# A change to a kernel

A Trainium2 kernel in raw Bass. Each change is traced through the code before it is run; then its result is given, and at the end why.

## The inputs

From the reference program:

~~~python
D_MODEL = 1024
BATCH = 1
SEQ = 512
DEPTH = 2
GRID_W = 64
CTX_LEN = 256
HEAD_DIM = 64
N_GROUPS = 4
GROUP_WIDTH = D_MODEL // N_GROUPS
MIX_WIDTH = N_GROUPS * GROUP_WIDTH
N_HEADS = GROUP_WIDTH // HEAD_DIM
N_KV_HEADS = N_HEADS // 2
KV_WIDTH = N_KV_HEADS * HEAD_DIM
WIN = 128
BLOCK = 128
NA_ROWS = 8
NA_COLS = 16
HGRN_CHUNK = 64
D_FF = 256 * ((8 * D_MODEL // 3 + 255) // 256)
CONV_W = 3
ROPE_BASE = 10000.0
ALPHA = (2 * DEPTH) ** 0.25
BETA = (8 * DEPTH) ** -0.25
EPS = 1e-6
IN_SPLIT = (GROUP_WIDTH, KV_WIDTH, KV_WIDTH,
            GROUP_WIDTH, KV_WIDTH, KV_WIDTH,
            GROUP_WIDTH, GROUP_WIDTH, GROUP_WIDTH, GROUP_WIDTH, GROUP_WIDTH,
            GROUP_WIDTH, GROUP_WIDTH, GROUP_WIDTH)
IN_WIDTH = sum(IN_SPLIT)
kernel_name = 'hybrid_parallel_groups_dit_block'
_drawn_inputs = setup_inputs
def setup_inputs(seed: int = 0) -> dict:
    key = jax.random.key(seed)
    ks = jax.random.split(key, 19)
    f32 = jnp.float32
    nrm = lambda k, shape, s: jax.random.normal(k, shape, f32) * s
    return {
        'x': nrm(ks[0], (BATCH, SEQ, D_MODEL), 1.0),
        'c': nrm(ks[1], (BATCH, D_MODEL), 1.0),
        'ctx': nrm(ks[2], (BATCH, CTX_LEN, D_MODEL), 1.0),
        'c_ctx': nrm(ks[3], (D_MODEL,), 1.0),
        'w_mod': nrm(ks[4], (DEPTH, D_MODEL, 6 * D_MODEL), 0.5 * D_MODEL ** -0.5),
        'b_mod': nrm(ks[5], (DEPTH, 6 * D_MODEL), 0.02),
        'w_in': nrm(ks[6], (DEPTH, D_MODEL, IN_WIDTH), D_MODEL ** -0.5),
        'w_out': nrm(ks[7], (DEPTH, MIX_WIDTH, D_MODEL), BETA * MIX_WIDTH ** -0.5),
        'ln_g': 1.0 + nrm(ks[8], (DEPTH, 2, D_MODEL), 0.02),
        'ln_b': nrm(ks[9], (DEPTH, 2, D_MODEL), 0.02),
        'attn_sink': nrm(ks[10], (DEPTH, N_HEADS), 1.0),
        'qk_norm': 1.0 + nrm(ks[11], (DEPTH, 2, HEAD_DIM), 0.02),
        'hgrn_lb_logits': nrm(ks[12], (2, DEPTH, GROUP_WIDTH), 1.0),
        'hgrn_onorm': 1.0 + nrm(ks[13], (DEPTH, GROUP_WIDTH), 0.02),
        'na_rpb': nrm(ks[14], (DEPTH, N_HEADS, 2 * NA_ROWS - 1, 2 * NA_COLS - 1), 0.1),
        'ffn_w_up': nrm(ks[15], (DEPTH, D_MODEL, 2 * D_FF), D_MODEL ** -0.5),
        'ffn_conv_w': nrm(ks[16], (DEPTH, CONV_W, 2 * D_FF), CONV_W ** -0.5),
        'ffn_conv_b': nrm(ks[17], (DEPTH, 2 * D_FF), 0.02),
        'ffn_w_down': nrm(ks[18], (DEPTH, D_FF, D_MODEL), BETA * D_FF ** -0.5),
    }
def setup_inputs(seed=0):
    import zlib
    import numpy as np
    out = dict(_drawn_inputs(seed))
    spreads = {}
    factors = {'ctx': 6.257,
     'c_ctx': 2.754,
     'b_mod': 5.721,
     'attn_sink': 64.0,
     'qk_norm': 8.0,
     'hgrn_lb_logits': 8.0,
     'hgrn_onorm': 47.695,
     'na_rpb': 64.0,
     'ffn_conv_b': 8.0}
    for name, (base, spread) in spreads.items():
        noise = np.random.default_rng([zlib.crc32(name.encode()), seed]).standard_normal(out[name].shape)
        drawn = base * np.exp(spread * noise) if base else spread * noise
        out[name] = jnp.asarray(drawn.astype(out[name].dtype))
    for name, factor in factors.items():
        out[name] = (out[name] * factor).astype(out[name].dtype)
    return out
~~~

## The kernel

This version passes the check below. Parts that the changes do not touch are left out, as marked.

~~~python
import concourse.bass as bass
from concourse import mybir
from contextlib import ExitStack
import math
D_MODEL, SEQ, CTX, DEPTH = 1024, 512, 256, 2
P = 128
KT = D_MODEL // P
TOK = SEQ + CTX
NLT, NCT = SEQ // P, CTX // P
NT = NLT + NCT
HEADS, HD = 4, 64
D_FF = 256 * ((8 * D_MODEL // 3 + 255) // 256)
FT = D_FF // P
ALPHA = (2 * DEPTH) ** 0.25
EPS = 1e-6
SCALE = HD ** -0.5
NEG = -1e30
LEVELS = 7
GRID_W, NA_ROWS, NA_COLS = 64, 8, 16
BIAS_ROWS = 2 * NA_ROWS - 2
SLOT = 2048
RING = 3
ACT_LEVELS = 2
KDN = 4
DN_GROUPS = -(-FT // KDN)
QA, KVA, QB, KVB, QC, IC, FCF, FCB, GC, QD, KD, VD = range(12)
IN_ORDER = (QC, GC, IC, FCF, FCB, QA, KVA, QB, KVB, QD, KD, VD)
FEATURE = (QC, FCF, FCB, QD, KD)
LATENT_ONLY = (QA, QB, QC, GC, QD)
OWN_SLOTS = 9
MOD_FIRST = 8
# ... lines 32 to 42 left out
        nxt = list(range(24)) if l + 1 < DEPTH else []
# ... lines 44 to 51 left out
STREAM = weight_stream()
SLOT_AT = {key: n for n, key in enumerate(STREAM)}
def ring_plan():
    last, count, plan, place = {}, [0] * RING, [], 0
    for n, (kind, l, _, _) in enumerate(STREAM):
        place = (place + 1) % RING
        if place == 0 and (kind in ("up", "down") or (kind == "mod" and l > 0)):
            place = 1
        count[place] += 1
        plan.append((place, count[place], last.get(place)))
        last[place] = n
    return plan
PLAN = ring_plan()
ENTRY = 2 * TOK + 2 * 512
def hybrid_backbone(nc, weights, x, ctx_in, consts, masks, params, bias_d, ln_rows, out):
    f32, u8 = mybir.dt.float32, mybir.dt.uint8
    f32r = mybir.dt.float32r
    ALU, ACT, AX = mybir.AluOpType, mybir.ActivationFunctionType, mybir.AxisListType.X
    stack = ExitStack()
    starts = {}
    def sb(name, cols, dt=f32):
        starts[name] = nc.sbuf_base
        return stack.enter_context(nc.sbuf_tensor(name, [P, cols], dt))
    def sem(name):
        return stack.enter_context(nc.semaphore(name))
    with stack:
        H = sb("H", NT * D_MODEL)
        X = sb("X", KT * TOK)
        U = sb("U", 21504)
        W = sb("W", 9984)
        WR = sb("WR", RING * SLOT)
        CN = sb("CN", 1024)
        MK = sb("MK", 2 * LEVELS * 64, u8)
        PR = sb("PR", 1312)
        MOD = sb("MOD", DEPTH * 96)
        SC = sb("SC", 104)
        ST = sb("ST", 4 * 32 + 64 + 64)
        PS = [stack.enter_context(nc.psum_tensor(f"PS{i}", [P, 1024], f32)) for i in range(4)]
        XH = nc.alloc_sbuf_tensor_at("XH", [P, KT * TOK], f32r, offset=starts["X"])
        XL = nc.alloc_sbuf_tensor_at("XL", [P, KT * TOK], f32r, offset=starts["U"] + 4 * FT * TOK)
        EU = nc.alloc_sbuf_tensor_at("EU", [P, 8 * ENTRY], f32r, offset=starts["U"])
        EW = nc.alloc_sbuf_tensor_at("EW", [P, 2 * ENTRY], f32r, offset=starts["W"] + 4 * 6656)
        WS = nc.alloc_sbuf_tensor_at("WS", [P, 2 * SLOT], f32r, offset=starts["W"] + 4 * 7680)
        def bank(n, cols=512):
            return PS[n // 2][:, (n % 2) * 512:(n % 2) * 512 + cols]
# ... lines 97 to 103 left out
        def uview(at, blocks, cols):
            return U[:, at:at + blocks * cols].rearrange("p (b c) -> p b c", b=blocks)
        cq, ci = uview(0, 2, TOK), uview(1536, NT, 256)
# ... lines 107 to 112 left out
        g3 = uview(0, FT, TOK)
        ident = CN[:, 0:128]
        cosv = CN[:, 128:384].rearrange("p (t d) -> p t d", t=NLT)
        sinv = CN[:, 384:640].rearrange("p (t d) -> p t d", t=NLT)
        amask = CN[:, 640:1024]
        mk4 = MK[:, :].rearrange("p (d m t) -> p d m t", d=2, m=LEVELS)
        cvec = PR[:, 0:16]
        bmod = PR[:, 16:112].rearrange("p (l j) -> p l j", l=DEPTH)
# ... lines 121 to 132 left out
        mhalf = SC[:, 64:64 + 32]
        mod3 = MOD[:, :].rearrange("p (l j v) -> p l j v", l=DEPTH, j=48)
        ring = WR[:, :].rearrange("p (r c) -> p r c", r=RING)
        raw = W[:, 0:1536].rearrange("p (r c) -> p r c", r=3)
        rot = W[:, 1536:3072].rearrange("p (r c) -> p r c", r=3)
        ra = W[:, 3072:3584]
        rb = W[:, 3584:4096]
        rss = W[:, 4096:4112]
        maccs = [W[:, a:a + 1024].rearrange("p (r v c) -> p r v c", r=2, v=2) for a in (5120, 6144)]
        macc_of = lambda mac: maccs[mac > 24 - MOD_FIRST][:, mac % 2]
        EX = [W[:, i * 1152:(i + 1) * 1152].rearrange("p (e t) -> p e t", e=9) for i in range(2)]
        QE = [W[:, 2304 + i * 1024:2304 + (i + 1) * 1024] for i in range(2)]
        QL = [q[:, P:].rearrange("p (m h t) -> p m h t", m=LEVELS, h=2) for q in QE]
        KE = [W[:, 4352 + i * 1024:4352 + (i + 1) * 1024].rearrange("p (e t) -> p e t", e=8) for i in range(2)]
        YB = [W[:, 6400 + i * 256:6400 + (i + 1) * 256] for i in range(2)]
        QK = [W[:, 6912 + i * 128:6912 + (i + 1) * 128] for i in range(2)]
        KB = [W[:, 7424 + i * 128:7424 + (i + 1) * 128] for i in range(4)]
        CB = [W[:, 7936 + i * 128:7936 + (i + 1) * 128] for i in range(2)]
        AT = [[W[:, 8192 + (2 * d + i) * 256:8192 + (2 * d + i + 1) * 256].rearrange("p (h t) -> p h t", h=2)
               for i in range(2)] for d in range(2)]
        SS = W[:, 9216:9728].rearrange("p (d b v) -> p d b v", d=2, b=2)
        KDT = [W[:, 9728 + i * 128:9728 + (i + 1) * 128] for i in range(2)]
        osq = W[:, 0:1536]
        PB = [W[:, i * 768:(i + 1) * 768] for i in range(3)]
        PT = [W[:, 2304 + i * 768:2304 + (i + 1) * 768] for i in range(2)]
        OB = [W[:, 3840 + i * 256:3840 + (i + 1) * 256] for i in range(2)]
# ... lines 159 to 166 left out
        DEC = ST[:, 216:220]
# ... lines 168 to 179 left out
        dve_step = sem("dve_step")
# ... lines 181 to 208 left out
        qe = sem("qe")
        ke = sem("ke")
        maps = sem("maps")
        kdt = sem("kdt")
        kd_in = sem("kd_in")
        atd = sem("atd")
        o_sum = sem("o_sum")
        kv_sum = sem("kv_sum")
# ... lines 217 to 247 left out
        def has_ctx(l):
            return l + 1 < DEPTH
        def tiles(l):
            return NT if has_ctx(l) else NLT
# ... lines 252 to 354 left out
        LAG = 2
# ... lines 356 to 424 left out
        def ga_before(m):
            return sum(4 if has_ctx(l) else 2 for l, _ in res[:m])
        def ro_parts(n):
            return sum(4 if has_ctx(l) else 2 for l in range(n))
        def flat_end(l):
            return [o for o in flat if o.a.l <= l][-1].done
# ... lines 431 to 462 left out
        def split_parts(q, nt):
            e = q.entry
            return (e[:, 0:nt * P], e[:, TOK:TOK + nt * P]), (e[:, 2 * TOK:2 * TOK + 512], e[:, 2 * TOK + 512:])
        def rows_of(q):
            return ring[:, PLAN[SLOT_AT[q.key]][0], (q.k % KDN) * 512:(q.k % KDN) * 512 + 512]
        def before_up(l):
            n = max(n for n in range(SLOT_AT["up", l, 0, 0]) if PLAN[n][0] == 0)
            return release[STREAM[n]]
        def wait_all(eng, *pairs):
            for s, v in pairs:
                if v > 0:
                    eng.wait_ge(s, v)
        def att_end(l):
            return len([a for a in atts if a.l <= l])
        def unit_end(l):
            us = [u for u in units if u.l <= l]
            return len(us), sum(u.out for u in us), sum(u.state for u in us)
        def mods_done(l):
            return 24 * (l + 1)
        def half_slot(u):
            return ring[:, PLAN[SLOT_AT[u.key]][0], :].rearrange("p (k h c) -> p k h c", k=KT, h=2)[:, :, u.half, :]
        def turned(u):
            return PS[1 + u.g % 2][:, LEVELS * P:(LEVELS + 1) * P]
        block = stack.enter_context(nc.Block())
        @block.sync
        def _(sp):
            for dst, src in ((PR[:, 0:1248], params), (CN[:, :], consts), (W[:, 0:2 * LEVELS * 64], masks)):
                sp.dma_start(dst, src).then_inc(consts_in, 16)
            sp.dma_start(h3[:, 0:NLT, :], x.rearrange("(t p) d -> p t d", p=P)).then_inc(h_in, 16)
            sp.dma_start(h3[:, NLT:NT, :], ctx_in.rearrange("(t p) d -> p t d", p=P)).then_inc(h_in, 16)
            for n, key in enumerate(STREAM):
                place, count, before = PLAN[n]
                if before is not None:
                    sp.wait_ge(*release[STREAM[before]])
                if place == 0 and key[1] > 0 and STREAM[before][1] < key[1]:
                    sp.wait_ge(acc_sum, 2 * tiles_before[2 * key[1]])
                half = key[0] == "down" and key[3] == DN_GROUPS - 1 and FT % KDN
                cols = (FT % KDN) * 512 if half else SLOT
                sp.dma_start(ring[:, place, 0:cols], weights[n, :, 0:cols]).then_inc(w_arrived[place], 16)
        @block.tensor
        def _(pe):
            def slot(key):
                place, count, _ = PLAN[SLOT_AT[key]]
                pe.wait_ge(w_arrived[place], 16 * count)
                return ring[:, place, :]
            def mod_products(wk, b):
                for jj in range(2):
                    for k in range(KT):
                        mm = pe.matmul(bank(b)[:, 2 * jj:2 * jj + 2], wk[:, k, jj * P:(jj + 1) * P], scv[:, k, :],
                                       start=(k == 0), stop=(k == KT - 1))
                mm.then_inc(mod_sum, 1)
            def mod_sums(mac, out4):
                pe.wait_ge(mac_done, mac)
                for jj in range(2):
                    for v in range(2):
                        mm = pe.matmul(out4[:, 2 * jj + v:2 * jj + v + 1], macc_of(mac)[:, v, jj * P:(jj + 1) * P], ones,
                                       start=True, stop=True)
                mm.then_inc(mod_sum, 1)
# ... lines 521 to 555 left out
            def projections(l, js):
                for j in js:
# ... lines 558 to 578 left out
                    for q in j.turns:
# ... lines 580 to 584 left out
                        if q.slot in (QA, QB):
                            for g in range(2):
                                for i in range(2):
                                    mm = pe.transpose(tb[:, g * 256 + i * P:g * 256 + (i + 1) * P],
                                                      r3[:, i, g * P:(g + 1) * P], ident)
                        else:
                            for i in range(2):
                                mm = pe.transpose(tb[:, i * P:(i + 1) * P], r3[:, i, 0:P], ident)
                        mm.then_inc(rot_tp, 1)
            def hgrn(l):
                us = units_of[l]
                wait_all(pe, (mod_done, own_of[l][-1].after[1]), (qk_in, max(j.r for j in jobs_of[l] if j.rope) + 1))
                def score_maps(u):
                    par = u.g % 2
                    pe.wait_ge(qe, u.no + 1)
                    pe.wait_ge(zeroed, l + 1)
                    for m in range(LEVELS):
                        mm = pe.matmul(PS[1 + par][:, m * P:(m + 1) * P], KE[par][:, m, :],
                                       QL[par][:, m, :, :].rearrange("p h t -> p (h t)"), start=True, stop=True)
                    mm.then_inc(maps, 1)
                def turn_keys(u):
                    pe.transpose(turned(u), KE[u.g % 2][:, 7, :], ident).then_inc(kdt, 1)
                def outputs(u):
                    vslice = ci[:, u.t, u.b * P:(u.b + 1) * P]
                    if u.out:
                        ob = bank(7)
                        pe.wait_ge(atd, u.no + 1)
                        if u.no >= 1:
                            pe.wait_ge(o_out, u.no)
                        if u.step >= 1:
                            prev = [w for w in us if w.d == u.d and w.b == u.b and w.step == u.step - 1][0]
                            pe.wait_ge(s_new, prev.ns + 1)
                        pe.matmul(ob[:, P:P + 2], QK[u.g % 2], sel, start=True, stop=True)
                        for hh in range(2):
                            oh = ob[:, hh * 64:(hh + 1) * 64]
                            pe.matmul(oh, QE[u.g % 2][:, 0:P], SS[:, u.d, u.b, hh * 64:(hh + 1) * 64],
                                      start=True, stop=False)
                            mm = pe.matmul(oh, AT[u.d][u.no % 2][:, hh, :], vslice[:, hh * 64:(hh + 1) * 64],
                                           start=False, stop=True)
                        mm.then_inc(o_sum, 1)
                    if u.state:
                        pe.wait_ge(kd_in, u.ns + 1)
                        if u.ns >= 1:
                            pe.wait_ge(s_new, u.ns)
                        pe.matmul(bank(6)[:, 0:P], KDT[u.ns % 2], vslice, start=True, stop=True).then_inc(kv_sum, 1)
                for i in range(len(us) + 1):
                    if i < len(us):
                        u = us[i]
                        pe.wait_ge(ke, u.g + 1)
                        if i >= 2:
                            if us[i - 2].out:
                                pe.wait_ge(atd, us[i - 2].no + 1)
                            if us[i - 2].state:
                                pe.wait_ge(kd_in, us[i - 2].ns + 1)
                        if u.out:
                            score_maps(u)
# ... lines 641 to 656 left out
            def attention(l):
# ... lines 658 to 661 left out
                def scores(a):
# ... lines 663 to 671 left out
                    if a.hi > a.lo:
                        pe.matmul(sbk[:, 0:(a.hi - a.lo) * P], q, kk[:, a.lo * P:a.hi * P], start=True, stop=True)
                    pe.matmul(sbk[:, 512:512 + CTX], q, kk[:, SEQ:TOK], start=True, stop=True).then_inc(sc_sum, 1)
                def turn(o):
                    if o.prev:
# ... lines 677 to 688 left out
                def values(a):
                    if a.h == 0 and a.quad - atts_of[l][0].quad >= 2:
                        pe.wait_ge(o_norm, a.quad - 1)
                    last = a.p_items[-1]
                    wait_all(pe, (pt_act, last.done[0]), (pt_dve, last.done[1]))
                    ob = bank(6 + a.quad % 2)[:, a.h * 64:(a.h + 1) * 64]
                    vc = slice(a.h * 64, a.h * 64 + 64) if a.grp == "D" else slice((a.h // 2) * 64, (a.h // 2) * 64 + 64)
                    for i, kt in enumerate(a.keys):
                        mm = pe.matmul(ob, PT[a.g % 2][:, i * P:(i + 1) * P], vv[a.grp][:, kt, vc],
                                       start=(i == 0), stop=(i == len(a.keys) - 1))
                    mm.then_inc(o_pv, 1)
# ... lines 700 to 729 left out
                def product(job, t, q):
                    acts, rows = split_parts(q, tiles(l))
                    for n, (a, b) in enumerate(((0, 0), (0, 1), (1, 0))):
                        mm = pe.matmul(bank((job + 4) % 8), acts[a][:, t * P:(t + 1) * P], rows[b],
                                       start=(q.k == 0 and n == 0), stop=(q.k == total - 1 and n == 2))
                    return mm
                def first_use(job):
                    if 4 <= job < 8:
                        pe.wait_ge(ga_in, ga_before(m + 1))
                    if job >= 8:
                        pe.wait_ge(acc_read, base + job - 8 + 1)
# ... lines 741 to 789 left out
        def _(act):
            steps = [0]
            def step(ins):
                steps[0] += 1
                ins.then_inc(act_step, 1)
                act.wait_ge(act_step, steps[0])
# ... lines 796 to 799 left out
            def modulate_latent(m):
                l, j0, _ = stages[m]
                act.wait_ge(mod_done, MOD_FIRST if m == 0 else mods_done(l))
                for k in range(KT):
                    act.wait_ge(tp_lat, KT * m + k + 1)
                    to = x3[:, k, 0:SEQ]
                    if m % 2:
                        to = xv[:, k % 2, :]
                        if k >= 2:
                            act.wait_ge(x_low, KT * (m // 2) + k - 1)
                    act.activation(to, bank(k % 2), ACT.Identity, bias=mod3[:, l, j0 + k, 0:1],
                                   scale=mod3[:, l, j0 + 8 + k, 0:1]).then_inc(x_lat, 1)
            def take_projections(l, js):
                dest = {QC: lambda a: cq[:, a, :], FCF: lambda a: cz[0][:, a, :], FCB: lambda a: cz[1][:, a, :],
                        QD: lambda a: qT["D"][:, a, :]}
                tok_dest = {IC: ci, GC: cg, VD: vv["D"]}
                for j in js:
                    if j.kind != "mod":
                        act.wait_ge(job_sum, j.sum)
                        ps3 = bank(j.bank).rearrange("p (i c) -> p i c", i=2)
                        if j.slot == KD:
                            lo, hi = (0, SEQ) if j.b == 0 else (SEQ, TOK)
                            act.wait_ge(padded, l + 1)
                            for hh in range(2):
                                rows = slice(64 * hh, 64 * hh + 64)
                                ins = act.activation(kT["D"][rows, 2 * j.a + hh, lo:hi], bank(j.bank)[rows, 0:hi - lo], ACT.Copy)
                        elif j.kind == "feat":
                            lo, hi = (0, SEQ) if j.b == 0 else (SEQ, TOK)
                            func, sc = {QC: (ACT.Silu, 1.0), FCF: (ACT.Exp, -1.0), FCB: (ACT.Exp, -1.0)}.get(
                                j.slot, (ACT.Copy, 1.0))
                            ins = act.activation(dest[j.slot](j.a)[:, lo:hi], bank(j.bank)[:, 0:hi - lo], func, scale=sc)
                        elif j.rope:
                            if j.slot in (KVA, KVB):
                                v = vv["A" if j.slot == KVA else "B"]
                                act.activation(v[:, 2 * j.a:2 * j.a + 2, :], ps3[:, :, P:], ACT.Copy)
                            if j.r >= 3:
                                act.wait_ge(roped, j.r - 2)
                            ins = act.activation(raw[:, j.r % 3, :], bank(j.bank), ACT.Copy)
                        else:
                            ins = act.activation(tok_dest[j.slot][:, 2 * j.a:2 * j.a + 2, :], ps3,
                                                 ACT.Silu if j.slot == GC else ACT.Copy)
                        ins.then_inc(job_act, 1)
                    for q in j.turns:
                        act.wait_ge(rot_tp, q.r + 1)
                        grp = "A" if q.slot in (QA, KVA) else "B"
                        tb = bank(6 + q.r % 2)
                        cols = slice(q.a * 256, q.a * 256 + 256)
                        if q.slot in (QA, QB):
                            ins = act.activation(qT[grp][:, :, cols], tb.rearrange("p (g t) -> p g t", g=2), ACT.Copy)
                        else:
                            act.wait_ge(padded, l + 1)
                            for hh in range(2):
                                rows = slice(64 * hh, 64 * hh + 64)
                                ins = act.activation(kT[grp][rows, hh, cols], tb[rows, 0:256], ACT.Copy)
                        ins.then_inc(qk_in, 1)
            def hgrn(l):
                us = units_of[l]
                act.preload_act_table_set("natural_log_exp_and_others")
                for i in range(-3, len(us)):
                    if 0 <= i + 3 < len(us):
                        u = us[i + 3]
                        act.wait_ge(yk, u.g + 1)
                        act.activation(YB[u.g % 2], YB[u.g % 2], ACT.Ln).then_inc(lnr, 1)
                    if 0 <= i + 2 < len(us):
                        u = us[i + 2]
                        last = (P - 1, 0)[u.d]
                        act.wait_ge(subs, u.g + 1)
                        if u.g >= 2:
                            act.wait_ge(ke, u.g - 1)
                        if u.g >= 2 and units[u.g - 2].out:
                            act.wait_ge(qe, units[u.g - 2].no + 1)
                        if u.ns >= 4:
                            act.wait_ge(s_new, u.ns - 3)
                        E, cb = EX[u.g % 2], CB[u.g % 2]
                        if u.out:
                            for m in range(ACT_LEVELS):
                                w = P >> m
                                for n in range(P // w):
                                    ref = n * w + w // 2 - 1 + u.d
                                    act.activation(E[:, 1 + m, n * w:(n + 1) * w], cb[:, n * w:(n + 1) * w], ACT.Abs,
                                                   bias=cb[:, ref:ref + 1], scale=-1.0)
                            step(act.activation(E[:, 1 + ACT_LEVELS:8, :], E[:, 1 + ACT_LEVELS:8, :], ACT.Abs))
                            act.activation(E[:, 0, :], cb, ACT.Exp)
                            act.activation(E[:, 1:8, :], E[:, 1:8, :], ACT.Exp, scale=-1.0)
                        act.activation(DEC[:, u.g % 4:u.g % 4 + 1], cb[:, last:last + 1], ACT.Exp)
                        act.activation(E[:, 8, :], cb, ACT.Exp, bias=cb[:, last:last + 1], scale=-1.0).then_inc(expd, 1)
                    if i >= 0 and us[i].state:
                        u = us[i]
                        act.wait_ge(kdt, u.ns + 1)
                        if u.ns >= 2:
                            act.wait_ge(kv_sum, u.ns - 1)
                        act.activation(KDT[u.ns % 2], turned(u), ACT.Copy).then_inc(kd_in, 1)
                    take_projections(l, beside.get((l, i - 1), []))
                for i in (len(us) - 1, len(us)):
                    take_projections(l, beside[l, i])
                n = 0
                for b in range(2):
                    for lo, hi in ((0, NLT), (NLT, tiles(l))):
                        if hi > lo:
                            act.wait_ge(ro_tp, ro_parts(l) + n + 1)
                            act.activation(x3[:, 4 + b, lo * P:hi * P], bank(n)[:, 0:(hi - lo) * P],
                                           ACT.Copy).then_inc(ro_in, 1)
                            n += 1
                act.dma_start(biasv, bias_d[l]).then_inc(bias_in, 16)
            def attention(l):
                au = atts_of[l]
                for i in range(len(au) + LAG + 3):
                    if i < len(au):
                        a = au[i]
                        sbk, pb = PS[a.g % 2], PB[a.g % 3]
                        nl = (a.hi - a.lo) * P
                        s4 = stat[:, a.quad % 4]
# ... lines 912 to 925 left out
                    for o in items_at[l, i]:
# ... lines 927 to 930 left out
                        if o.kind == "p":
                            if o.a.g - au[0].g >= 2:
                                act.wait_ge(o_pv, o.a.g - 1)
                            act.activation(PT[o.a.g % 2][:, o.lo * P:o.hi * P], tb[:, 0:(o.hi - o.lo) * P],
                                           ACT.Copy).then_inc(pt_act, 1)
                        else:
                            k0 = {"A": 0, "B": 2, "D": 6}[o.a.grp]
                            act.activation(x3[:, k0:k0 + 2, o.a.t * P:(o.a.t + 1) * P],
                                           tb[:, 0:256].rearrange("p (k t) -> p k t", k=2),
                                           ACT.Copy).then_inc(pt_act, 1)
            def gates(m):
                l, i = res[m]
                base = ga_before(m)
                n = 0
                for v in range(2 if has_ctx(l) else 1):
                    for hf in range(2):
                        act.wait_ge(ga_sum, base + n + 1)
                        if n == 0:
                            act.dma_start(lnp, ln_rows[2 * l + i].partition_broadcast(P)).then_inc(ln_in, 16)
                        act.activation(gav[:, v, hf * 512:(hf + 1) * 512], bank(2 * v + hf), ACT.Copy).then_inc(ga_in, 1)
                        n += 1
                src = (x3, g3)[i]
                if i == 0:
                    wait_all(act, (pt_act, flat_end(l)[0]), (ro_in, ro_parts(l + 1)))
                for q in k_tiles[m]:
# ... lines 956 to 959 left out
                    acts, rows = split_parts(q, tiles(l))
                    act.activation(acts[0], src[:, q.k, 0:tiles(l) * P], ACT.Copy).then_inc(tile_high, 1)
                    act.activation(rows[0], rows_of(q), ACT.Copy).then_inc(tile_high, 1)
            def ffn(l):
                n = TOK if has_ctx(l) else SEQ
                def gate(j):
                    jg = FT * l + j
                    act.wait_ge(conv_done, 2 * jg + 1)
                    if jg >= 2:
                        act.wait_ge(hid_ready, jg - 1)
                    act.activation(sl[jg % 2][:, 0:n], at[jg % 2][:, 0:n], ACT.Silu).then_inc(gate_ready, 1)
                act.wait_ge(*before_up(l))
                real = [u for u in ups_of[l] if u.kind == "up"]
                def high_part(u):
                    if u.half == 0:
                        act.wait_ge(w_arrived[PLAN[SLOT_AT[u.key]][0]], 16 * PLAN[SLOT_AT[u.key]][1])
                    if u.c >= 2:
                        act.wait_ge(up_sum, u.c - 1)
                    act.activation(ws5[:, u.c % 2, 0], half_slot(u), ACT.Copy).then_inc(w_high, 1)
                high_part(real[0])
                high_part(real[1])
# ... lines 981 to 1008 left out
        def _(dve):
            steps = [0]
            def mark(ins):
                steps[0] += 1
                ins.then_inc(dve_step, 1)
            def step(ins):
                mark(ins)
                dve.wait_ge(dve_step, steps[0])
# ... lines 1017 to 1054 left out
            step(dve.tensor_copy(MK[:, :], W[:, 0:2 * LEVELS * 64]))
            def mod_out(l, i, src):
                b = bmod[:, l, 2 * i:2 * i + 2].unsqueeze(2).broadcast_to([P, 2, 2])
                o = mod3[:, l, 2 * i:2 * i + 2, :]
                s3 = src[:, 0:4].rearrange("p (j v) -> p j v", j=2)
                if 4 <= i < 8 or 16 <= i < 20:
                    step(dve.tensor_tensor(o, s3, b, ALU.add))
                    dve.tensor_scalar(o, o, 1.0, None, ALU.add).then_inc(mod_done, 1)
                else:
                    dve.tensor_tensor(o, s3, b, ALU.add).then_inc(mod_done, 1)
# ... lines 1065 to 1087 left out
            def rotate(j):
# ... lines 1089 to 1135 left out
                for i in range(2):
# ... lines 1137 to 1146 left out
                    for f in range(2):
                        ins = dve.tensor_tensor(b5[:, :, :, f, :], s5[:, :, :, 1 - f, :],
                                                t5[:, :, f, :].unsqueeze(1).broadcast_to([P, heads, 2, HD // 4]), ALU.mult)
                        mark(ins)
                dve.wait_ge(dve_step, steps[0])
# ... lines 1152 to 1163 left out
                    elif j.is_e:
                        lo, hi = (0, SEQ) if j.b == 0 else (SEQ, TOK)
                        d = 0 if j.slot == FCF else 1
                        z = cz[d][:, j.a, lo:hi]
                        e = 2 * d + j.a
                        dve.wait_ge(job_act, j.after[0])
                        step(dve.tensor_scalar(z, z, 1.0, None, ALU.add))
                        step(dve.reciprocal(z, z))
                        dve.tensor_scalar(z, z, oml4[:, l, e:e + 1], lb4[:, l, e:e + 1], ALU.mult,
                                          ALU.add).then_inc(e_in, 1)
                    elif j.rope:
                        rotate(j)
            def later(a, u, w):
                return a.rearrange("p (n f t) -> p n f t", f=2, t=w)[:, :, 1 - u.d, :]
            def hgrn(l):
                us = units_of[l]
                dve.wait_ge(rot_tp, max(j.r for j in jobs_of[l] if j.rope) + 1)
                step(dve.memset(W[:, 2304:4352], 0.0))
                dve.memset(W[:, 8192:9728], 0.0).then_inc(zeroed, 1)
                dve.wait_ge(zeroed, l + 1)
                for i in range(-2, len(us) + 1):
                    if 0 <= i + 2 < len(us):
                        u = us[i + 2]
                        E, cb, ln = EX[u.g % 2], CB[u.g % 2], YB[u.g % 2]
                        dve.wait_ge(lnr, u.g + 1)
                        if u.g >= 2:
                            dve.wait_ge(expd, u.g - 1)
                            dve.wait_ge(ke, u.g - 1)
                            dve.wait_ge(subs, u.g)
                            if units[u.g - 2].out:
                                dve.wait_ge(qe, units[u.g - 2].no + 1)
                        r = slice(None, None, 1 - 2 * u.d)
                        scan = dve.tensor_tensor_scan(cb[:, r], ln[:, 0:P][:, r], ln[:, P:2 * P][:, r], 0.0,
                                                      ALU.add, ALU.add)
                        if not u.out:
                            scan.then_inc(subs, 1)
                        else:
                            step(scan)
                            for m in range(ACT_LEVELS, LEVELS):
                                half = P >> (m + 1)
                                ref = half - 1 + u.d
                                c3 = cb.rearrange("p (n w) -> p n w", w=2 * half)
                                ins = dve.tensor_tensor(E[:, 1 + m, :].rearrange("p (n w) -> p n w", w=2 * half), c3,
                                                        c3[:, :, ref:ref + 1].broadcast_to([P, P // (2 * half), 2 * half]),
                                                        ALU.subtract)
                            ins.then_inc(subs, 1)
                    nxt = us[i + 1] if 0 <= i + 1 < len(us) and us[i + 1].out else None
                    cur = us[i] if 0 <= i < len(us) and us[i].out else None
                    if nxt:
                        u = nxt
                        dve.wait_ge(expd, u.g + 1)
                        if u.no >= 2:
                            dve.wait_ge(o_sum, u.no - 1)
                        dve.tensor_tensor(QE[u.g % 2][:, 0:P], EX[u.g % 2][:, 0, :], cq[:, u.b, u.t * P:(u.t + 1) * P],
                                          ALU.mult)
                    if cur:
                        u = cur
                        if u.no >= 2:
                            dve.wait_ge(o_sum, u.no - 1)
                        dve.wait_ge(maps, u.no + 1)
                        maps4 = PS[1 + u.g % 2][:, 0:LEVELS * P].rearrange("p (m h c) -> p m h c", m=LEVELS, h=2)
                    for m in range(LEVELS):
                        w = P >> (m + 1)
                        if nxt:
                            for hh in range(2):
                                rows = slice(64 * hh, 64 * hh + 64)
                                ins = dve.tensor_tensor(
                                    QL[nxt.g % 2][rows, m, hh, :].rearrange("p (n t) -> p n t", t=w),
                                    later(EX[nxt.g % 2][rows, 1 + m, :], nxt, w),
                                    later(cq[rows, nxt.b, nxt.t * P:(nxt.t + 1) * P], nxt, w), ALU.mult)
                            if m == LEVELS - 1:
                                ins.then_inc(qe, 1)
                        if cur:
                            if m >= 1:
                                dve.wait_ge(dve_step, steps[0])
                            if (m + 1) * P > 512 >= m * P and u.state:
                                dve.wait_ge(kd_in, u.ns + 1)
                            dst = AT[u.d][u.no % 2].rearrange("p h (n f t) -> p h n f t", f=2, t=w)[:, :, :, 1 - u.d, :]
                            src = maps4[:, m, :, :].rearrange("p h (n t) -> p h n t", t=w)
                            msk = mk4[:, u.d, m, :].rearrange("p (n t) -> p n t", t=w).unsqueeze(1)
                            ins = dve.copy_predicated(dst, msk.broadcast_to([P, 2, 64 // w, w]), src)
                            if m < LEVELS - 1:
                                mark(ins)
                            else:
                                ins.then_inc(atd, 1)
                    if cur:
                        dve.wait_ge(atd, u.no + 1)
                    if i >= 1:
                        u = us[i - 1]
                        if u.out:
                            dve.wait_ge(o_sum, u.no + 1)
# ... lines 1255 to 1259 left out
                            if u.d == 1:
                                step(dve.tensor_tensor(o, base, o, ALU.add))
                                base = o
                            for hh in range(2):
                                c = slice(64 * hh, 64 * hh + 64)
                                ins = dve.scalar_tensor_tensor(o[:, c], ci[:, u.t, u.b * P + 64 * hh:u.b * P + 64 * hh + 64],
                                                               ob[:, P + hh:P + hh + 1], base[:, c], ALU.mult, ALU.add)
                            ins.then_inc(o_out, 1)
                        if u.state:
                            dve.wait_ge(kv_sum, u.ns + 1)
                            if u.ns >= 1:
                                dve.wait_ge(s_new, u.ns)
                            for hh in range(2):
                                rows, cols = slice(64 * hh, 64 * hh + 64), slice(64 * hh, 64 * hh + 64)
                                s = SS[rows, u.d, u.b, cols]
                                ins = dve.scalar_tensor_tensor(s, s, DEC[rows, u.g % 4:u.g % 4 + 1], bank(6)[rows, cols],
                                                               ALU.mult, ALU.add)
# ... lines 1277 to 1367 left out
                def normalise(t):
                    b = bnb[:, (tb + t) % 3, :]
                    dve.wait_ge(rstd_ready, tb + t + 1)
                    step(dve.scalar_tensor_tensor(h3[:, t, :], h3[:, t, :], b[:, 12:13], lnp[:, 0:1024], ALU.subtract,
                                                  ALU.mult))
                    dve.scalar_tensor_tensor(h3[:, t, :], h3[:, t, :], b[:, 14:15], lnp[:, 1024:2048], ALU.mult,
                                             ALU.add).then_inc(ln_done, 1)
                def low_parts(qs):
                    for q in qs:
                        dve.wait_ge(tile_high, 2 * q.q + 1)
                        high, low = split_parts(q, nt)[0]
                        dve.tensor_tensor(low, (x3, g3)[i][:, q.k, 0:nt * P], high, ALU.subtract).then_inc(acts_low, 1)
# ... lines 1380 to 1444 left out
        def _(pool):
            steps = [0]
            def step(ins):
                steps[0] += 1
                ins.then_inc(pool_step, 1)
                pool.wait_ge(pool_step, steps[0])
            roots = [0]
            pool.wait_ge(halves, 1)
            def head_roots(l):
                for j in jobs_of[l]:
                    if j.rope and j.slot in (QB, KVB):
                        heads = 4 if j.slot == QB else 2
                        pool.wait_ge(ss_ready, roots[0] + 1)
                        for i in range(2):
                            ins = pool.tensor_tensor(rss[:, 8 + 4 * i:8 + 4 * i + heads], rss[:, 4 * i:4 * i + heads],
                                                     mhalf[:, 0:heads], ALU.pow)
                        ins.then_inc(root_ready, 1)
                        roots[0] += 1
            def hgrn(l):
                us = units_of[l]
                pool.wait_ge(e_in, e_end[l])
                for i in range(-3, len(us)):
                    if 0 <= i + 3 < len(us):
                        u = us[i + 3]
                        f = cz[u.d][:, u.b, u.t * P:(u.t + 1) * P]
                        y = YB[u.g % 2]
                        if u.g >= 2:
                            pool.wait_ge(subs, u.g - 1)
                        if u.g >= 4:
                            pool.wait_ge(ke, u.g - 3)
                        pool.tensor_scalar(y[:, 0:P], f, 2.0 ** -60, None, ALU.max)
                        step(pool.tensor_scalar(y[:, P:2 * P], f, 2.0 ** -60, 2.0 ** 60, ALU.min, ALU.mult))
                        pool.tensor_scalar(y[:, P:2 * P], y[:, P:2 * P], 2.0 ** -63, None, ALU.max)
                        pool.tensor_scalar(KB[u.g % 4], f, -1.0, 1.0, ALU.mult, ALU.add).then_inc(yk, 1)
                    if 0 <= i + 1 < len(us):
                        u = us[i + 1]
                        pool.wait_ge(expd, u.g + 1)
                        pool.wait_ge(yk, u.g + 1)
                        if u.g >= 2:
                            w = units[u.g - 2]
                            if w.out:
                                pool.wait_ge(o_sum, w.no + 1)
                            if w.state:
                                pool.wait_ge(kdt, w.ns + 1)
                        lo = 0 if u.out else 7
                        if u.out:
                            pool.tensor_tensor(QK[u.g % 2], cq[:, u.b, u.t * P:(u.t + 1) * P], KB[u.g % 4], ALU.mult)
                        pool.tensor_tensor(KE[u.g % 2][:, lo:8, :], EX[u.g % 2][:, 1 + lo:9, :],
                                           KB[u.g % 4].unsqueeze(1).broadcast_to([P, 8 - lo, P]), ALU.mult).then_inc(ke, 1)
                n = 2 * tiles(l) * 2
                pool.wait_ge(ro_sq, l + 1)
                step(pool.tensor_scalar(ross[:, 0:n], ross[:, 0:n], 1.0 / HD, EPS, ALU.mult, ALU.add))
                pool.tensor_tensor(ross[:, 0:n], ross[:, 0:n], mhalf[:, 0:n], ALU.pow).then_inc(ro_rstd, 1)
            def layer_norm(m):
                l, i = res[m]
                nt, tb = tiles(l), tiles_before[m]
                for q in k_tiles[m]:
                    pool.wait_ge(tile_high, 2 * q.q + 2)
                    high, low = split_parts(q, nt)[1]
                    pool.tensor_tensor(low, rows_of(q), high, ALU.subtract).then_inc(rows_low, 1)
                for t in range(nt):
                    b = bnb[:, (tb + t) % 3, :]
                    pool.wait_ge(bn_ready, tb + t + 1)
                    step(pool.tensor_scalar(b[:, 14:15], b[:, 13:14], EPS, None, ALU.add))
                    pool.tensor_tensor(b[:, 14:15], b[:, 14:15], mhalf[:, 0:1], ALU.pow).then_inc(rstd_ready, 1)
# ... lines 1510 to 1517 left out
                def low_part(u):
                    pool.wait_ge(w_high, u.c + 1)
                    pool.tensor_tensor(ws5[:, u.c % 2, 1], half_slot(u), ws5[:, u.c % 2, 0],
                                       ALU.subtract).then_inc(w_low, 1)
# ... lines 1522 to 1530 left out
            def pad_keys(l):
                if l:
                    pool.wait_ge(acc_sum, 2 * tiles_before[2 * l])
                    pool.wait_ge(rstd_ready, tiles_before[2 * l])
                for g in "ABD":
                    for hh in range(2):
                        ins = pool.memset(kT[g][64 * (1 - hh):64 * (1 - hh) + 64, hh::2, :], 0.0)
                ins.then_inc(padded, 1)
# ... lines 1539 to 1556 left out
    rows = lambda a: a.reshape(NLT, P, HD).transpose(1, 0, 2).reshape(P, -1)
# ... lines 1558 to 1568 left out
def kernel(x, c, ctx, c_ctx, w_mod, b_mod, w_in, w_out, ln_g, ln_b, attn_sink, qk_norm, hgrn_lb_logits,
# ... lines 1570 to 1573 left out
    A = np.asarray
# ... lines 1575 to 1610 left out
    aps = [nc.dram_tensor(f"in_{k}", v.shape, mybir.dt.from_np(v.dtype), kind="ExternalInput").ap()
           for k, v in arrays.items()]
    out = nc.dram_tensor("out_h", (SEQ, D_MODEL), mybir.dt.float32, kind="ExternalOutput").ap()
# ... lines 1614 to 1617 left out
~~~

## The check

Each version is built for the chip and then run in the instruction-level simulator with its race detector on. The run must end, and the outputs must be finite and agree with the reference within bounds. A version can fail by a data race, a semaphore race, a deadlock, NaN or inf, wrong values, a read of memory that it has not written, or a refusal by the build. The simulator fills memory that was never written with NaN and refuses most reads of bytes that still belong to an earlier tile.

## Change 1, to the kernel above

~~~diff
--- before.py
+++ after.py
@@ -142,7 +142,7 @@
         macc_of = lambda mac: maccs[mac > 24 - MOD_FIRST][:, mac % 2]
         EX = [W[:, i * 1152:(i + 1) * 1152].rearrange("p (e t) -> p e t", e=9) for i in range(2)]
         QE = [W[:, 2304 + i * 1024:2304 + (i + 1) * 1024] for i in range(2)]
-        QL = [q[:, P:].rearrange("p (m h t) -> p m h t", m=LEVELS, h=2) for q in QE]
+        QL = [q[:, P:].rearrange("p (m t) -> p m t", m=LEVELS) for q in QE]
         KE = [W[:, 4352 + i * 1024:4352 + (i + 1) * 1024].rearrange("p (e t) -> p e t", e=8) for i in range(2)]
         YB = [W[:, 6400 + i * 256:6400 + (i + 1) * 256] for i in range(2)]
         QK = [W[:, 6912 + i * 128:6912 + (i + 1) * 128] for i in range(2)]
@@ -481,8 +481,12 @@
             return 24 * (l + 1)
         def half_slot(u):
             return ring[:, PLAN[SLOT_AT[u.key]][0], :].rearrange("p (k h c) -> p k h c", k=KT, h=2)[:, :, u.half, :]
-        def turned(u):
-            return PS[1 + u.g % 2][:, LEVELS * P:(LEVELS + 1) * P]
+        def maps_of(u, hh):
+            return bank(2 + 2 * (u.g % 2) + hh)[:, 0:LEVELS * 64]
+        def turned(u, hh):
+            return bank(2 + 2 * (u.g % 2) + hh)[:, LEVELS * 64:LEVELS * 64 + 64]
+        def later(a, u, w):
+            return a.rearrange("p (n f t) -> p n f t", f=2, t=w)[:, :, 1 - u.d, :]
         block = stack.enter_context(nc.Block())
         @block.sync
         def _(sp):
@@ -599,11 +603,17 @@
                     pe.wait_ge(qe, u.no + 1)
                     pe.wait_ge(zeroed, l + 1)
                     for m in range(LEVELS):
-                        mm = pe.matmul(PS[1 + par][:, m * P:(m + 1) * P], KE[par][:, m, :],
-                                       QL[par][:, m, :, :].rearrange("p h t -> p (h t)"), start=True, stop=True)
+                        w = P >> (m + 1)
+                        for hh in range(2):
+                            rows = slice(64 * hh, 64 * hh + 64)
+                            mm = pe.matmul(maps_of(u, hh)[:, m * 64:(m + 1) * 64], KE[par][rows, m, :],
+                                           later(QL[par][rows, m, :], u, w), start=True, stop=True)
                     mm.then_inc(maps, 1)
                 def turn_keys(u):
-                    pe.transpose(turned(u), KE[u.g % 2][:, 7, :], ident).then_inc(kdt, 1)
+                    for hh in range(2):
+                        rows = slice(64 * hh, 64 * hh + 64)
+                        mm = pe.transpose(turned(u, hh), KE[u.g % 2][rows, 7, :], ident[rows, rows])
+                    mm.then_inc(kdt, 1)
                 def outputs(u):
                     vslice = ci[:, u.t, u.b * P:(u.b + 1) * P]
                     if u.out:
@@ -888,7 +898,8 @@
                         act.wait_ge(kdt, u.ns + 1)
                         if u.ns >= 2:
                             act.wait_ge(kv_sum, u.ns - 1)
-                        act.activation(KDT[u.ns % 2], turned(u), ACT.Copy).then_inc(kd_in, 1)
+                        both = PS[1 + u.g % 2].rearrange("p (h c) -> p h c", h=2)[:, :, LEVELS * 64:LEVELS * 64 + 64]
+                        act.activation(KDT[u.ns % 2].rearrange("p (h c) -> p h c", h=2), both, ACT.Copy).then_inc(kd_in, 1)
                     take_projections(l, beside.get((l, i - 1), []))
                 for i in (len(us) - 1, len(us)):
                     take_projections(l, beside[l, i])
@@ -1173,12 +1184,9 @@
                                           ALU.add).then_inc(e_in, 1)
                     elif j.rope:
                         rotate(j)
-            def later(a, u, w):
-                return a.rearrange("p (n f t) -> p n f t", f=2, t=w)[:, :, 1 - u.d, :]
             def hgrn(l):
                 us = units_of[l]
                 dve.wait_ge(rot_tp, max(j.r for j in jobs_of[l] if j.rope) + 1)
-                step(dve.memset(W[:, 2304:4352], 0.0))
                 dve.memset(W[:, 8192:9728], 0.0).then_inc(zeroed, 1)
                 dve.wait_ge(zeroed, l + 1)
                 for i in range(-2, len(us) + 1):
@@ -1214,32 +1222,24 @@
                         dve.wait_ge(expd, u.g + 1)
                         if u.no >= 2:
                             dve.wait_ge(o_sum, u.no - 1)
-                        dve.tensor_tensor(QE[u.g % 2][:, 0:P], EX[u.g % 2][:, 0, :], cq[:, u.b, u.t * P:(u.t + 1) * P],
-                                          ALU.mult)
+                        dve.tensor_tensor(QE[u.g % 2].rearrange("p (e t) -> p e t", e=8), EX[u.g % 2][:, 0:8, :],
+                                          cq[:, u.b, u.t * P:(u.t + 1) * P].unsqueeze(1).broadcast_to([P, 8, P]),
+                                          ALU.mult).then_inc(qe, 1)
                     if cur:
                         u = cur
                         if u.no >= 2:
                             dve.wait_ge(o_sum, u.no - 1)
                         dve.wait_ge(maps, u.no + 1)
-                        maps4 = PS[1 + u.g % 2][:, 0:LEVELS * P].rearrange("p (m h c) -> p m h c", m=LEVELS, h=2)
+                        if u.state:
+                            dve.wait_ge(kdt, u.ns + 1)
+                        maps4 = PS[1 + u.g % 2].rearrange("p (h m c) -> p h m c", h=2, c=64)
                     for m in range(LEVELS):
                         w = P >> (m + 1)
-                        if nxt:
-                            for hh in range(2):
-                                rows = slice(64 * hh, 64 * hh + 64)
-                                ins = dve.tensor_tensor(
-                                    QL[nxt.g % 2][rows, m, hh, :].rearrange("p (n t) -> p n t", t=w),
-                                    later(EX[nxt.g % 2][rows, 1 + m, :], nxt, w),
-                                    later(cq[rows, nxt.b, nxt.t * P:(nxt.t + 1) * P], nxt, w), ALU.mult)
-                            if m == LEVELS - 1:
-                                ins.then_inc(qe, 1)
                         if cur:
                             if m >= 1:
                                 dve.wait_ge(dve_step, steps[0])
-                            if (m + 1) * P > 512 >= m * P and u.state:
-                                dve.wait_ge(kd_in, u.ns + 1)
                             dst = AT[u.d][u.no % 2].rearrange("p h (n f t) -> p h n f t", f=2, t=w)[:, :, :, 1 - u.d, :]
-                            src = maps4[:, m, :, :].rearrange("p h (n t) -> p h n t", t=w)
+                            src = maps4[:, :, m, :].rearrange("p h (n t) -> p h n t", t=w)
                             msk = mk4[:, u.d, m, :].rearrange("p (n t) -> p n t", t=w).unsqueeze(1)
                             ins = dve.copy_predicated(dst, msk.broadcast_to([P, 2, 64 // w, w]), src)
                             if m < LEVELS - 1:
~~~

### Trace

1. The diff, hunk by hunk.
- `QL` becomes `[P, 7, 128]` over `QE[:, 128:1024]`. The head axis goes.
- `turned(u)` becomes `turned(u, hh)`: columns 448:512 of bank 2+2·par+hh. `maps_of(u, hh)` is columns 0:448 of that bank. `later` moves to the shared scope.
- PE `score_maps`: 14 matmuls on 64 rows each replace 7 on 128 rows. `turn_keys`: two transposes replace one.
- ACT: the `KDT` copy reads `[P, 2, 64]` from two banks.
- DVE: the old `later` goes, and the memset of `W[:, 2304:4352]` with its step goes.
- DVE: `QE` is written by one product, which carries `qe`. A `kdt` wait is added, the `kd_in` wait inside the level loop is removed, and `maps4` is re-laid.

2. Sizes. `QE[i]` has 1024 columns, so `q[:, P:]` has 896 = 7·128. `maps_of` takes 7·64 = 448 columns and `turned` takes 448:512, so each bank is filled exactly to 512 fp32. For par 0 the banks are 2 and 3, for par 1 they are 4 and 5. These are `PS[1+par]`, as before. No output crosses a bank.

3. Are the map values the same? The old `QL[rows, m, hh]` held head hh on its own 64 rows and memset zeros on the others, so a 128-row contraction gave only that head's sum. The new one contracts rows 64·hh to 64·hh+63 directly: stationary `[64, 128]`, output `[128, 64]`. For m=0, w=64, `later` gives `[64, 1, 64]`. For m=3, w=8, it gives `[64, 8, 8]`. For m=6, w=1, it gives `[64, 64, 1]`. Each has 64 elements in the order the old `QL` packed them.
The operand now has two free dimensions against a flat output of 64. The counts agree. The Trainium skill does not say that the shapes must match in rank, and a strided moving operand is an access pattern of steps and counts.

4. Does anyone write all of `QL` before PE reads it? The single product writes `[P, 8, P]` from `EX[:, 0:8, :]` and broadcast `cq`. Block 0 is E0·q as before, and block 1+m is E(1+m)·q. ACT writes blocks 1 and 2 by Abs in all segments (m=0: 1 segment of 128; m=1: 2 of 64). DVE subtract fills blocks 3 to 7, then ACT exponentiates 0 and 1:8 before `expd`. The halves newly computed but not read by PE are exp of a non-positive number times q, which is finite. The removed memset has no remaining reader that needs its zeros.

5. The removed memset also wrote over the region of `rot`, `ra`, `rb` and `rss`. Which waits went with it? The `rot_tp` wait stays ahead of it, so PE has finished reading `rot`. `dve.wait_ge(zeroed, l + 1)` stays and is met by a later DVE memset. The skill's PSUM page calls the VectorE queue strict FIFO, so earlier DVE accesses to `ra`, `rb` and `rss` are behind that completion. Pool's `rss` reads precede `root_ready`; the consumer inside `rotate` is left out, but all rope jobs must have reached PE for `rot_tp` to reach its maximum. For layer 1, `PT` lies in the same columns; its PE reads are earlier than layer 1's rotated transposes in PE order. The region is free.

6. `qe` semantics. Each out unit still increments `qe` once. Unit no=0 gives 1, a middle no=5 gives 6. PE waits `u.no + 1`; ACT waits on `qe` before it refills `EX[u.g % 2]`. The sole instruction reading EX and writing QE carries the increment. Earlier the increment was on the last of 15 products. The reuse of `QE` is held by `o_sum >= u.no - 1`, raised after both `score_maps` and the `QE[:, 0:P]` product of that unit; matmuls complete in program order.

7. Row tiles on PE. hh=0 is row tile 0, hh=1 is row tile 64. The skill's PSUM page warns that different row tiles must not write one bank together. hh=0 always targets bank 2+2·par and hh=1 always bank 3+2·par, in maps and transposes alike, so two row tiles never share a bank. Every matmul has `start=True, stop=True`; clearing bits elsewhere in the bank loses no data because no group stays open.

8. Transposes. Input `[64, 128]`, identity `ident[rows, rows]` `[64, 64]` starting on the same partition, output `[128, 64]`. For hh=1, `ident[64:128, 64:128]` is the unit matrix. `KDT` columns hh·64+c receive head hh, matching the old `[P, 128]` turn. The increment sits on the second transpose. The ACT source from `"p (h c)"` with h=2 has c=512, sliced 448:512, and the target is `[P, 2, 64]`. Calling `rearrange` on the tensor itself is a form the language allows.

9. Bank reuse. Before unit i, PE waits `atd` and `kd_in` of unit i-2, covering DVE and ACT readers of the same pair. Unit i-1 uses the other pair. `s_new`, `kv_sum` and banks 6 and 7 are untouched.

10. PE write against DVE read. The transposes now write in both map banks, so DVE must not start m=0 before them. `dve.wait_ge(kdt, u.ns + 1)` stands before the first level, for state units; a unit without state has no `KDT` consumer. The exact place of `turn_keys` is left out. Can the wait deadlock? Before the change DVE waited `kd_in` at m=4, ahead of `atd` and ahead of the m=6 `qe` of the next unit, and `kd_in` itself needs `kdt`. The new wait needs no more than that, and `qe` for the next unit is now raised earlier. No cycle is added.

11. ACT read against DVE read. The old test `(m + 1) * P > 512 >= m * P` is true at m=4 only, and held DVE off the second bank until ACT had finished reading `turned`. Now both engines start on `kdt`: ACT reads columns 448:512, DVE reads 0:448, in the same banks. Nothing orders them. The bytes are disjoint and both are reads, so there is no data hazard. The skill's PSUM page says that even read with read from two engines on one bank and quadrant raises a collision on silicon. That is a real exposure on the chip. Whether the simulator's detector counts two reads as a conflict is not shown; a race ordinarily needs a write, and the writer here, PE, is ordered by `kdt`.

12. DVE consumer. `maps4` splits 1024 as h=2, m=8, c=64; `[:, :, m, :]` is at h·512 + m·64, which is where `maps_of` wrote. The eighth block is `turned` and is never read by levels 0 to 6. The step counts: levels 0 to 5 still `mark`, level 6 carries `atd`, and the removed products carried no `mark`. Mask shape `[P, 2, 64/w, w]` agrees with src and dst.

13. Weighing. Values, sizes, counts and buffer lifetimes hold. The riskiest new access is ACT's copy of `turned` beside DVE's predicated copies in the same banks. It is read with read on disjoint columns, and the only write there is closed by `dve.wait_ge(kdt, u.ns + 1)`. A detector that flags read pairs would make it a bank conflict. A smaller doubt is the rank of the moving operand. The forecast leans to a pass, with the bank conflict as main alternative.

Verdict before the run: it passes the check (chance of passing: 66 in 100).

### Result

The version failed with a data race.

~~~text
PsumBankConflict: PSUM bank conflict (core 0): Activation READ(PS1) and the earlier DVE READ(PS1) both use PSUM bank 2, partitions 0-31, and nothing orders them: the earlier instruction is DVE instruction #467 and engine Activation is only synchronized with DVE instructions through #464.
Prior Instruction I-15310 : DVE CopyPredicated wait:S[dve_step]>=352 out=[dt.float32@W_set+8224:[[9984, 128], [64, 4], [1, 32]]] in=[dt.uint8@MK_set+64:[[896, 128], [0, 2], [1, 64]], dt.float32@PS1_set+64:[[1024, 128], [512, 2], [1, 64]]]  update:S[dve_step]++1
Current Instruction I-11689 : ACT Activation wait:S[kdt]>=1 out=[dt.float32@W_set+9728:[[9984, 128], [1, 128]]] in=[dt.float32@PS1_set+448:[[1024, 128], [512, 2], [1, 64]], 0, 1, 0] func=ActivationFunctionType.Copy  update:S[kd_in]++1
~~~

## Trying a fix

Step 11 found this fault. The message's Prior Instruction is the m=1 `copy_predicated` (PS1+64, `dve_step` 352); its Current Instruction is ACT's `KDT` copy (PS1+448, `kdt` >= 1). They share bank 2, and DVE's added `kdt` wait leaves them unordered.

~~~diff
--- before.py
+++ after.py
@@ -1232,5 +1232,5 @@
                         dve.wait_ge(maps, u.no + 1)
                         if u.state:
-                            dve.wait_ge(kdt, u.ns + 1)
+                            dve.wait_ge(kd_in, u.ns + 1)
                         maps4 = PS[1 + u.g % 2].rearrange("p (h m c) -> p h m c", h=2, c=64)
                     for m in range(LEVELS):
~~~

`kd_in` rises when ACT's copy has completed, and that copy waits for both transposes, so one wait orders every level's read after ACT and PE, in both banks. The count `u.ns + 1` is that of the removed wait. Waiting before m=0 could close a cycle, but the next unit's `qe` product is issued earlier and `kd_in` never needs this unit's `atd`. A hidden fault elsewhere in the re-laid products is the main remaining risk. Chance of passing: 86 in 100.

The patched version passed the check.

The run confirms that waiting for `kd_in` before the first level removes the conflict and that no other fault then stops the check; the patched version was not run on a chip. The patch cures the fault without excess order, because every level now reads both banks. It gives up the overlap of a state unit's predicated copies with ACT's `KDT` copy, and for levels 0 to 3 DVE now also waits for what ACT does before that copy. The place of `turn_keys` is in left-out lines, so the try's argument that no cycle closes could not be finished from the print; that the run ended shows that none did there. No other printed place needs mending.

## Why change 1 failed

The skill's PSUM page gives the rule: two engines on one bank and quadrant collide, two reads included, even on disjoint columns. Before the change, the `kd_in` wait before m=4 kept it: a unit's turned keys lay in its second bank only, and m=0 to 3 read the first. On a chip, that page measured error 1004 and mostly wrong data for overlapping ScalarE and VectorE reads. This kernel's overlap was not run there.

The trace in hindsight. Step 11 found the exact pair, wrote that nothing orders them and cited the page that names read with read as a collision. It then excused it: "there is no data hazard" and "a race ordinarily needs a write". The first is false on the chip, where colliding reads mostly return wrong data. The second was assumed, and the check counts the pair as a data race. The passing code already showed the need: DVE was held for `kd_in`, ACT's read completion, before m=4, although columns 512:896 of levels 4 to 6 never overlap 896:1024. A guard against PE's transpose alone would have needed only `kdt`.

Step 13 repeated the excuse with "the only write there is closed by `dve.wait_ge(kdt, u.ns + 1)`". Step 9 holds, but it covers PE's writes against the readers, not the two readers against each other.

Step 13's smaller doubt, the rank of the moving operand, is no fault: the patched version keeps those matmuls and passes. Step 7 holds as well, with the row tiles split over two banks. Step 10 holds for PE's write against DVE's read; the patched version gets that order through `kd_in`, which ACT raises only after `kdt`.

To carry over. When a change re-lays PSUM columns or drops a wait between any two of TensorE, ScalarE and VectorE, list every bank and quadrant that each engine reads or writes and require an order for each shared one, reads against reads included.
